# A change to a kernel

A Trainium2 kernel in Tile. Each change is traced through the code before it is run; then its result is given, and at the end why.

## The inputs

From the reference program:

~~~python
D_MODEL = 1024
BATCH = 1
SEQ = 1024
DEPTH = 1
CTX_LEN = 256
GRID_W = 64
LRU_WIDTH = 512
LRU_HEADS = 8
LRU_HEAD_DIM = LRU_WIDTH // LRU_HEADS
LRU_CONV_W = 4
LRU_CONV_LEFT = 2
LRU_C = 8.0
MLA_HEADS = 8
QK_NOPE_DIM = 64
QK_ROPE_DIM = 32
QK_HEAD_DIM = QK_NOPE_DIM + QK_ROPE_DIM
V_HEAD_DIM = 64
Q_LORA_RANK = 256
KV_LORA_RANK = 128
MLA_WIDTH = MLA_HEADS * V_HEAD_DIM
MLA_SCALE = QK_HEAD_DIM ** -0.5
ROPE_PAIRS_PER_AXIS = QK_ROPE_DIM // 4
ROPE_BASE = 10000.0
Q_BLOCK = 128
MIX_WIDTH = LRU_WIDTH + MLA_WIDTH
OFF_GATE = LRU_WIDTH
OFF_CQ = 2 * LRU_WIDTH
OFF_CKV = OFF_CQ + Q_LORA_RANK
OFF_KR = OFF_CKV + KV_LORA_RANK
IN_PROJ_WIDTH = OFF_KR + QK_ROPE_DIM
D_FF = 2816
FFN_CONV_W = 3
FFN_CONV_LEFT = 1
N_MOD = 6
NORM_EPS = 1e-6
kernel_name = "hybrid_rglru_mla_convffn_dit_layer"
~~~

The reference program's inputs, by name, type and shape:

~~~text
x: float32 [1, 1024, 1024]
c: float32 [1, 1024]
ctx: float32 [1, 256, 1024]
c_ctx: float32 [1024]
w_mod: float32 [1, 1024, 6144]
b_mod: float32 [1, 6144]
g_pre_mix: float32 [1, 1024]
g_post_mix: float32 [1, 1024]
g_pre_ffn: float32 [1, 1024]
g_post_ffn: float32 [1, 1024]
w_in: float32 [1, 1024, 1440]
lru_conv_w: float32 [1, 4, 512]
lru_conv_b: float32 [1, 512]
lru_w_a: float32 [1, 2, 8, 64, 64]
lru_b_a: float32 [1, 2, 512]
lru_w_x: float32 [1, 2, 8, 64, 64]
lru_b_x: float32 [1, 2, 512]
lru_lambda: float32 [1, 2, 512]
mla_g_q: float32 [1, 256]
mla_w_uq: float32 [1, 256, 768]
mla_g_kv: float32 [1, 128]
mla_w_ukv: float32 [1, 128, 1024]
w_out: float32 [1, 1024, 1024]
ffn_w_up: float32 [1, 1024, 5632]
ffn_conv_w: float32 [1, 3, 5632]
ffn_conv_b: float32 [1, 5632]
ffn_w_down: float32 [1, 2816, 1024]
~~~

## The kernel

This version passes the check below. Parts that the changes do not touch are left out, as marked.

~~~python
from contextlib import ExitStack
import concourse.bass as bass
import concourse.tile as tile
from concourse import mybir
from concourse._compat import with_exitstack
F32 = mybir.dt.float32
F32R = mybir.dt.float32r
AF = mybir.ActivationFunctionType
ALU = mybir.AluOpType
AX = mybir.AxisListType
PSUM = bass.MemoryType.PSUM
D = 1024
SEQ = 1024
# ... lines 14 to 19 left out
TOKW = 416
# ... lines 21 to 28 left out
def hybrid_layer_kernel(ctx: ExitStack, tc: tile.TileContext, A, out, dump=None):
    nc = tc.nc
    V, S, G, T = nc.vector, nc.scalar, nc.gpsimd, nc.tensor
    cst = ctx.enter_context(tc.tile_pool(name="cst", bufs=1))
    sp_ = ctx.enter_context(tc.tile_pool(name="sp", bufs=4))
    lp = ctx.enter_context(tc.tile_pool(name="lp", bufs=30))
    wp = ctx.enter_context(tc.tile_pool(name="wp", bufs=5))
    rp_ctx = ExitStack()
    rp = rp_ctx.enter_context(tc.tile_pool(name="rp", bufs=12, reuse_waits="tile"))
    cnt = [0]
    def L(dt=F32, shape=(128, 1024)):
        cnt[0] += 1
        return lp.tile(list(shape), dt, tag="L", name=f"l{cnt[0]}")
    def W(dt=F32, shape=(128, 1024)):
        cnt[0] += 1
        return wp.tile(list(shape), dt, tag="W", name=f"w{cnt[0]}")
    def R(dt=F32, shape=(128, 1280)):
        cnt[0] += 1
        return rp.tile(list(shape), dt, tag="R", name=f"r{cnt[0]}")
    def C(shape, dt=F32):
        cnt[0] += 1
        return cst.tile(list(shape), dt, name=f"c{cnt[0]}")
    def f(ap):
        return ap.bitcast(F32)
    def copy(e, o, i):
        if e == "a":
            S.activation(o, i, AF.Copy)
        elif e == "v":
            V.tensor_copy(o, i)
        else:
            G.tensor_scalar(out=o, in0=i, scalar1=1.0, scalar2=1.0, op0=ALU.mult, op1=ALU.mult)
    def lo(e, o, src, hi):
        (V if e == "v" else G).tensor_tensor(o, src, f(hi), ALU.subtract)
    def split(src, hi, lo_, eh, el):
        copy(eh, hi, src)
        lo(el, lo_, src, hi)
    tc_ms = ctx.enter_context(tc.manual_schedule())
    pk = C([128, NPK])
    nc.sync.dma_start(out=pk, in_=A["pk"])
    ident = C([128, 128])
    nc.sync.dma_start(out=ident, in_=A["ident"])
    ropet = C([128, 2, 8, 32])
    nc.sync.dma_start(out=ropet, in_=A["rope"].rearrange("p (c t d) -> p c t d", c=2, t=8))
    ones = C([128, 128])
    V.memset(ones, 1.0)
    def P(name, i=0, n=None):
        o, w = _OFF[name]
        n = w - i if n is None else n
        return pk[:, o + i:o + i + n]
    def rstd_of(dst, ss, n, inv):
        cnt[0] += 1
        vt = sp_.tile([128, 2, 10], F32, tag="rs", name=f"rs{cnt[0]}")
        v, t = vt[:, 0, 0:n], vt[:, 1, 0:n]
        V.tensor_scalar(out=v, in0=ss, scalar1=inv, scalar2=EPS, op0=ALU.mult, op1=ALU.add)
        S.activation(t, v, AF.Sqrt)
        V.reciprocal(out=dst, in_=t)
        V.tensor_tensor(t, dst, dst, ALU.mult)
        V.scalar_tensor_tensor(out=t, in0=t, scalar=-0.5, in1=v, op0=ALU.mult, op1=ALU.mult)
        V.scalar_tensor_tensor(out=dst, in0=t, scalar=1.5, in1=dst, op0=ALU.add, op1=ALU.mult)
    sil = C([128, 16])
# ... lines 89 to 98 left out
    def load_x(i):
        t = xt[i] = W()
        src = A["ctx"][i * 128:(i + 1) * 128, :] if i < 2 else A["x"][(i - 2) * 128:(i - 1) * 128, :]
        nc.sync.dma_start(out=t, in_=src)
    pe_ctx = ExitStack()
    ps0 = pe_ctx.enter_context(tc.tile_pool(name="ps0", bufs=1, space=PSUM, reuse_waits="tile"))
    def mod_raw(b, kp):
        col = (1024 if b < 2 else 0) + (b % 2) * 512
        raw = L(F32, (128, 2, 512))
# ... lines 108 to 115 left out
    def h_stats(g):
        for i in (2 * g, 2 * g + 1):
            junk = W()
            S.activation(junk, xt[i], AF.Square, accum_out=ss[:, i:i + 1])
        sl = slice(2 * g, 2 * g + 2)
        rstd_of(rs[:, sl], ss[:, sl], 2, 1.0 / D)
        for i in (2 * g, 2 * g + 1):
            V.tensor_scalar(out=xt[i], in0=xt[i], scalar1=rs[:, i:i + 1], scalar2=None, op0=ALU.mult)
    def h_tr(g):
        px = px_of[g] = ps0.tile([128, 8, 256], F32, tag="px", name=f"px{g}", bufs=1)
# ... lines 126 to 128 left out
    def h_mod(g):
        px = px_of[g]
        s = 1 if g == 0 else 0
        for kq in range(2):
            if g == 0:
                hhi["c", kq], hlo["c", kq] = L(F32R, (128, 4, 256)), L(F32R, (128, 4, 256))
            else:
                half = (g - 1) // 2
# ... lines 137 to 139 left out
            tmp = L(F32, (128, 4, 256))
# ... lines 141 to 157 left out
    def load_tok(i):
        t = L(F32, (128, 2, TOKW))
        nc.sync.dma_start(out=t, in_=A["w_tok"][:, i * 2 * TOKW:(i + 1) * 2 * TOKW].rearrange("p (k n) -> p k n", k=2))
        wtr.append(t)
    def split_tok(i):
        h_, l_ = R(F32R, (128, 2, TOKW)), R(F32R, (128, 2, TOKW))
        split(wtr[i], h_, l_, "g", "v")
        wt_hi.append(h_)
        wt_lo.append(l_)
    def mod_out(b, mm):
        rows = L(F32, (128, 512))
        S.activation(rows, mm, AF.Copy)
        pt = ps0.tile([128, 4, 128], F32, tag="po", name=f"mt{b}", bufs=2)
        for m in range(4):
            T.transpose(pt[:, m, :], rows[:, m * 128:(m + 1) * 128], ident)
        tlo = C([128, 4, 2])
        V.tensor_copy(tlo, pt[:, :, 2:4])
        V.tensor_tensor(modv[:, b // 2, (b % 2) * 4:(b % 2) * 4 + 4, :], pt[:, :, 0:2], tlo, ALU.add)
    order = [(b, kp) for b in range(4) for kp in range(4)]
    AHEAD = 6
    pend = {q: mod_raw(*q) for q in order[:AHEAD]}
    late = None
    for n, (b, kp) in enumerate(order):
        if kp == 0:
            mm = ps0.tile([128, 512], F32, tag="mm", name=f"mm{b}", bufs=2)
        raw = pend.pop((b, kp))
        hi, lw = L(F32R, (128, 2, 512)), L(F32R, (128, 2, 512))
        split(raw, hi, lw, "a", "v")
        for j in range(2):
            k = kp * 2 + j
            T.matmul(mm, cs[:, k, :], hi[:, j, :], start=(k == 0), stop=False)
            T.matmul(mm, cs[:, k, :], lw[:, j, :], start=False, stop=(k == 7))
# ... lines 190 to 204 stand in the diff
        if kp == 3:
            late = (b, mm)
    mod_out(*late)
    a1 = C([128, 8, 2])
    s1 = C([128, 8, 2])
    bsc = P("bmod", 0, 8)[:, :, None].to_broadcast([128, 8, 2])
    bsh = P("bmod", 8, 8)[:, :, None].to_broadcast([128, 8, 2])
    gpm = P("gpm")[:, :, None].to_broadcast([128, 8, 2])
# ... lines 213 to 225 stand in the diff
        for k in range(8):
            a_hi, a_lo = h_rng(hhi, k, t0, 128), h_rng(hlo, k, t0, 128)
            b_hi, b_lo = wt_hi[k // 2][:, k % 2, :], wt_lo[k // 2][:, k % 2, :]
            T.matmul(po, a_hi, b_hi, start=(k == 0), stop=False)
            T.matmul(po, a_hi, b_lo, start=False, stop=False)
            T.matmul(po, a_lo, b_hi, start=False, stop=(k == 7))
        if i % 2 == 0:
# ... lines 233 to 244 stand in the diff
        def load(k):
# ... lines 246 to 255 stand in the diff
                acc[0] = r
                (G if e == "g" else V).tensor_scalar(out=r, in0=r, scalar1=c, scalar2=1.0, op0=ALU.mult, op1=ALU.mult)
            elif e == "g":
                G.tensor_scalar(out=r, in0=r, scalar1=c, scalar2=1.0, op0=ALU.mult, op1=ALU.mult)
                G.tensor_tensor(acc[0], acc[0], r, ALU.add)
            else:
                V.scalar_tensor_tensor(out=acc[0], in0=r, scalar=c, in1=acc[0], op0=ALU.mult, op1=ALU.add)
        def end():
# ... lines 264 to 271 stand in the diff
                T.matmul(po, ones, acc[0][:, cols], start=True, stop=True)
                if n < 2:
                    x = acc[0][:, cols].rearrange("p (k n) -> p k n", k=4)
# ... lines 275 to 291 stand in the diff
            load_x(2 * g + 4)
            load_x(2 * g + 5)
            h_stats(g + 2)
        if g < 4:
            h_tr(g + 1)
# ... lines 297 to 307 stand in the diff
    CH3 = ((0, 512), (512, 512), (1024, 256))
    def load_w(src):
        t = W()
        nc.sync.dma_start(out=t, in_=src)
        return t
    def prep_w(raw, eh, el):
        hi, lw = W(F32R), W(F32R)
        split(raw, hi, lw, eh, el)
        return hi, lw
    def proj(w, chunks, name):
        hi, lw = w
        po = ps1.tile([128, 1536], F32, tag="big", name=name, bufs=2)
        for k in range(8):
            wh, wl = hi[:, k * 128:(k + 1) * 128], lw[:, k * 128:(k + 1) * 128]
            for t0, n in chunks:
                T.matmul(po[:, t0:t0 + n], wh, h_rng(hhi, k, t0, n), start=(k == 0), stop=False)
            for t0, n in chunks:
                T.matmul(po[:, t0:t0 + n], wh, h_rng(hlo, k, t0, n), start=False, stop=False)
            for t0, n in chunks:
                T.matmul(po[:, t0:t0 + n], wl, h_rng(hhi, k, t0, n), start=False, stop=(k == 7))
        return po
    nl, sp, z, z2, q = (C([128, 8]) for _ in range(5))
    V.tensor_scalar(out=nl, in0=P("lam"), scalar1=-1.0, scalar2=None, op0=ALU.mult)
    V.tensor_tensor(z, nl, P("lam"), ALU.max)
    S.activation(z, z, AF.Exp, scale=-1.0)
    V.tensor_scalar(out=sp, in0=z, scalar1=2.0, scalar2=None, op0=ALU.add)
    V.reciprocal(out=sp, in_=sp)
    V.tensor_tensor(z, z, sp, ALU.mult)
    V.tensor_tensor(z2, z, z, ALU.mult)
    V.tensor_scalar(out=q, in0=z2, scalar1=1.0 / 15, scalar2=None, op0=ALU.mult)
    for d in (13, 11, 9, 7, 5, 3):
        V.scalar_tensor_tensor(out=q, in0=q, scalar=1.0 / d, in1=z2, op0=ALU.add, op1=ALU.mult)
    V.scalar_tensor_tensor(out=q, in0=q, scalar=1.0, in1=z, op0=ALU.add, op1=ALU.mult)
    V.tensor_scalar(out=nl, in0=nl, scalar1=0.0, scalar2=None, op0=ALU.max)
    V.scalar_tensor_tensor(out=sp, in0=q, scalar=2.0, in1=nl, op0=ALU.mult, op1=ALU.add)
    n8, n16, p8 = (C([128, 8]) for _ in range(3))
    V.tensor_scalar(out=n8, in0=sp, scalar1=-8.0, scalar2=None, op0=ALU.mult)
    V.tensor_scalar(out=n16, in0=sp, scalar1=-16.0, scalar2=None, op0=ALU.mult)
    V.tensor_scalar(out=p8, in0=sp, scalar1=8.0, scalar2=None, op0=ALU.mult)
    wg = {}
    def load_wg(m):
        raw = L(F32, (128, 4, 128))
        nc.sync.dma_start(out=raw, in_=A["wg"][:, m * 512:(m + 1) * 512].rearrange("p (i n) -> p i n", i=4))
        t = L(F32R, (128, 2, 4, 128))
        split(raw, t[:, 0], t[:, 1], "g", "g")
        wg[m] = t
    SEG = ((0, SEQ), (SEQ, CTX))
    xc, xch, xcl = {}, {}, {}
    def conv(m, po):
        xr = R()
        S.activation(xr, po[:, 0:NTOK], AF.Copy)
        x = xc[m] = R()
        cw = [P("cw", m * 4 + k, 1) for k in range(4)]
        G.tensor_scalar(out=x, in0=xr, scalar1=cw[2], scalar2=P("cb", m, 1), op0=ALU.mult, op1=ALU.add)
        for o, n in SEG:
            for k, d in ((0, -2), (1, -1), (3, 1)):
                a, b = (o - d, o + n) if d < 0 else (o, o + n - d)
                V.scalar_tensor_tensor(out=x[:, a:b], in0=xr[:, a + d:b + d], scalar=cw[k], in1=x[:, a:b],
                                       op0=ALU.mult, op1=ALU.add)
        xch[m], xcl[m] = R(F32R), R(F32R)
        split(x, xch[m], xcl[m], "g", "v")
    def gate(m, d, g):
        wh, wl = wg[m][:, 0, d * 2 + g, :], wg[m][:, 1, d * 2 + g, :]
        po = ps1.tile([128, 1536], F32, tag="big", name=f"pg{m}{d}{g}", bufs=2)
        for a, n in CH3:
            T.matmul(po[:, a:a + n], wh, xch[m][:, a:a + n], start=True, stop=False)
        for a, n in CH3:
            T.matmul(po[:, a:a + n], wh, xcl[m][:, a:a + n], start=False, stop=False)
        for a, n in CH3:
            T.matmul(po[:, a:a + n], wl, xch[m][:, a:a + n], start=False, stop=True)
# ... lines 378 to 387 stand in the diff
        au = []
        for d in range(2):
            r, i = ri[d]
            c = slice(d * 4 + m, d * 4 + m + 1)
            a, a2 = R(), R()
            S.activation(a, r, AF.Exp, scale=n8[:, c])
            S.activation(a2, r, AF.Exp, scale=n16[:, c])
            S.activation(r, r, AF.Tanh, scale=p8[:, c])
            G.tensor_tensor(i, i, xc[m], ALU.mult)
            V.scalar_tensor_tensor(out=a2, in0=a2, scalar=1.0, in1=r, op0=ALU.add, op1=ALU.mult)
            au.append((a, a2, i, r))
        return au
    def scans(m, au):
        for a, a2, i, h in au:
            S.activation(a2, a2, AF.Sqrt)
        hs = []
        for d in range(2):
            a, a2, i, h = au[d]
            V.tensor_tensor(i, a2, i, ALU.mult)
            if d == 0:
                V.tensor_tensor_scan(out=h[:, SEQ:], data0=a[:, SEQ:], data1=i[:, SEQ:], initial=0.0, op0=ALU.mult, op1=ALU.add)
                V.tensor_tensor_scan(out=h[:, :SEQ], data0=a[:, :SEQ], data1=i[:, :SEQ], initial=h[:, NTOK - 1:NTOK],
                                     op0=ALU.mult, op1=ALU.add)
            else:
                V.tensor_tensor_scan(out=h[:, SEQ:][:, ::-1], data0=a[:, SEQ:][:, ::-1], data1=i[:, SEQ:][:, ::-1],
                                     initial=0.0, op0=ALU.mult, op1=ALU.add)
# ... lines 414 to 443 stand in the diff
            for r in range(2):
# ... lines 445 to 502 stand in the diff
        for i in range(8):
            T.transpose(pt[:, i * 128:(i + 1) * 128], tok_of(i)[:, k * 128:(k + 1) * 128], ident)
        h_, l_ = L(F32R), L(F32R)
        S.activation(h_, pt, AF.Copy, scale=P("gq", k, 1))
# ... lines 507 to 566 stand in the diff
    def prep_steps(h):
        st = []
        def q_():
            QH[h] = (L(F32R), L(F32R))
            copy("a", QH[h][0][0:96], qt[h][0:96])
        def ql(c):
            lo("g", QH[h][1][0:96, c], qt[h][0:96, c], QH[h][0][0:96, c])
        st += [q_, lambda: ql(slice(0, 512)), lambda: ql(slice(512, 1024))]
        kh, kl = KT[h % 2]
        p, r = h // 2, slice(64 * (h % 2), 64 * (h % 2) + 64)
        src = {}
        def k_():
            if h % 2:
                src["k"] = R()
                copy("g", src["k"][0:64, 0:SEQ], kraw[p][r])
                copy("g", src["k"][0:64, SEQ:], kctx[r, p, :])
        def kh_():
            for a, n in SEG:
                x = src["k"][0:64, a:a + n] if h % 2 else (kraw[p][r] if a == 0 else kctx[r, p, :])
                src[a] = x
                copy("a", kh[0:64, a:a + n], x)
        def kl_(a, n):
            o = 0 if a < SEQ else SEQ
            lo("g", kl[0:64, a:a + n], src[o][:, a - o:a - o + n], kh[0:64, a:a + n])
        st += [k_, kh_, lambda: kl_(0, 512), lambda: (kl_(512, 512), kl_(SEQ, CTX))]
        def v_(ps):
            if h not in VS:
                VS[h] = R(F32R, (128, 5, 2, 128))
            for i in ps:
                x = vraw[i][:, :, h * 64:(h + 1) * 64]
                split(x, VS[h][:, i, :, 0:64], VS[h][:, i, :, 64:128], "a", "g")
        st += [lambda: v_((0, 1, 2)), lambda: v_((3, 4))]
        return st
# ... lines 600 to 602 left out
    ymla = {}
    CK = ((0, 512), (512, 512), (1024, 256))
    UN = ((0, 4), (4, 4), (8, 2))
    stat = C([128, 4, 8])
# ... lines 607 to 611 left out
        (qh, ql), (kh, kl) = QH[h], KT[h % 2]
# ... lines 613 to 616 left out
        V.tensor_reduce(out=stat[:, i % 4, c:c + 1], in_=ps[:, :n], op=ALU.min, axis=AX.X)
    def smax(i):
        st = stat[:, i % 4, :]
        V.tensor_reduce(out=st[:, 3:4], in_=st[:, 0:3], op=ALU.min, axis=AX.X)
    def softmax(i):
        st = stat[:, i % 4, :]
        p = pt_[i] = R()
        for c, (a, n) in enumerate(CK):
            S.activation(p[:, a:a + n], sc.pop((i, c))[:, :n], AF.Exp, scale=-1.0, bias=st[:, 3:4],
                         accum_out=st[:, 4 + c:5 + c])
    def norm_p(i):
        st, p = stat[:, i % 4, :], pt_[i]
        V.tensor_reduce(out=st[:, 7:8], in_=st[:, 4:7], op=ALU.add, axis=AX.X)
        V.reciprocal(out=st[:, 7:8], in_=st[:, 7:8])
        for a, n in ((0, 512), (512, 768)):
            G.tensor_scalar(out=p[:, a:a + n], in0=p[:, a:a + n], scalar1=st[:, 7:8], scalar2=1.0, op0=ALU.mult, op1=ALU.mult)
    def t_unit(i, u):
        j, e = divmod(i, 2)
        c0, n = UN[u]
        if (j, u) not in PH:
            if u < 2:
                PH[j, u] = (L(F32R, (128, 4, 256)), L(F32R, (128, 4, 256)))
            else:
                x = W(F32R, (128, 2, 2, 256))
                PH[j, u] = (x[:, 0], x[:, 1])
        hi, lw = (x[:, :, e * 128:(e + 1) * 128] for x in PH[j, u])
        ps = ps3.tile([128, 4, 128], F32, tag="t", name=f"t{i}_{u}", bufs=2)
        for c in range(n):
            T.transpose(ps[:, c, :], pt_[i][:, (c0 + c) * 128:(c0 + c + 1) * 128], ident)
        S.activation(hi, ps[:, 0:n, :], AF.Copy)
        V.tensor_tensor(lw, ps[:, 0:n, :], f(hi), ALU.subtract)
    def pv(j, part):
        h, q = j // 4, j % 4
        if part == 0:
            OT[j] = ps3.tile([128, 256], F32, tag="o", name=f"o{j}", bufs=1)
        o = OT[j]
        for c in range(5 * part, 5 * part + 5):
            u = 0 if c < 4 else (1 if c < 8 else 2)
            hi, lw = (x[:, c - UN[u][0], :] for x in PH[j, u])
            v = VS[h][:, c // 2, c % 2, :]
            T.matmul(o, v, hi, start=(c == 0), stop=False)
            T.matmul(o, v, lw, start=False, stop=(c == 9))
        if part == 1:
            if (h, q) in ((0, 0), (2, 0), (4, 0), (6, 0)):
                ymla[h // 2] = L()
            r = slice(64 * (h % 2), 64 * (h % 2) + 64)
            y = ymla[h // 2][r, q * 256:(q + 1) * 256]
            S.activation(y, o[64:128], AF.Copy)
            V.tensor_tensor(y, o[0:64], y, ALU.add)
    for st in prep_steps(0):
        st()
    steps = []
    for i in range(NT + 4):
# ... lines 670 to 687 left out
        if steps and i % 8 < 7:
            for _ in range(2 if i % 8 >= 5 else 1):
                if steps:
                    steps.pop()()
    pe_ctx.close()
    if dump:
        dump("mla", [ymla[p] for p in range(4)])
    x1_d = ctx.enter_context(tc.tile_pool(name="x1d", bufs=1, space=bass.MemoryType.DRAM)).tile([SEQ, D], F32, name="x1")
    a2 = C([128, 8])
    s2 = C([128, 8])
    V.tensor_tensor(a2, mod2[:, 0, :], P("bmod", 16, 8), ALU.add)
    V.scalar_tensor_tensor(out=a2, in0=a2, scalar=1.0, in1=P("gpf"), op0=ALU.add, op1=ALU.mult)
    V.tensor_tensor(s2, mod2[:, 1, :], P("bmod", 24, 8), ALU.add)
    pe_ctx = ExitStack()
    ps4 = pe_ctx.enter_context(tc.tile_pool(name="ps4", bufs=2, space=PSUM, reuse_waits="tile"))
    wo = []
    for k in range(8):
        raw = W()
        nc.sync.dma_start(out=raw, in_=A["w_out"][k * 128:(k + 1) * 128, :])
# ... lines 707 to 715 stand in the diff
    yhl = {}
    def y_half(hf):
        for k in range(8):
            t = yhl[k] = R(F32R, (128, 2, 512))
            split(ysrc[k][:, hf * 512:(hf + 1) * 512], t[:, 0], t[:, 1], "a", "g")
    def out_tile(i):
        po = ps4.tile([128, 1024], F32, tag="o", name=f"po{i}", bufs=2)
        t = slice((i % 4) * 128, (i % 4) * 128 + 128)
        for k in range(8):
            yh, yl = yhl[k][:, 0, t], yhl[k][:, 1, t]
            for w, st, en in ((yh, k == 0, False), (yl, False, k == 7)):
                for n in range(2):
                    T.matmul(po[:, n * 512:(n + 1) * 512], w, wo[k][0][:, n * 512:(n + 1) * 512], start=st, stop=en)
                if st or w is yh:
# ... lines 730 to 732 left out
    def resid(i, po):
        junk = W()
        c = slice(i, i + 1)
        xr = L()
        nc.sync.dma_start(out=xr, in_=A["x"][i * 128:(i + 1) * 128, :])
        S.activation(junk, po, AF.Square, accum_out=ssy[:, c])
        rstd_of(rsy[:, c], ssy[:, c], 1, 1.0 / D)
        z = L()
        V.scalar_tensor_tensor(out=z, in0=po, scalar=rsy[:, c], in1=gt1, op0=ALU.mult, op1=ALU.mult)
        V.tensor_tensor(z, z, xr, ALU.add)
        nc.sync.dma_start(out=x1_d[i * 128:(i + 1) * 128, :], in_=z)
        S.activation(xr, z, AF.Square, accum_out=ssx[:, c])
        rstd_of(rsx[:, c], ssx[:, c], 1, 1.0 / D)
# ... lines 746 to 755 stand in the diff
                for kp in (2 * kq, 2 * kq + 1):
                    h2h[hf, kp], h2l[hf, kp] = L(F32R, (128, 2, 512)), L(F32R, (128, 2, 512))
            tmp = W(F32, (128, 4, 256))
# ... lines 759 to 767 stand in the diff
                split(tmp[:, 2 * j:2 * j + 2, :], h2h[hf, kp][:, :, o:o + 256], h2l[hf, kp][:, :, o:o + 256], "g", "v")
# ... lines 769 to 774 stand in the diff
        if i % 4 == 3:
            h2_group(i // 2 - 1)
            h2_group(i // 2)
    pe_ctx.close()
    if dump:
        dump("h2", [h2h[0, 1], h2l[0, 1], h2h[1, 3], h2l[1, 3]])
    rp_ctx.close()
    NP = FF // 128
    fp = ctx.enter_context(tc.tile_pool(name="fp", bufs=15, reuse_waits="tile"))
    ps5 = ctx.enter_context(tc.tile_pool(name="ps5", bufs=2, space=PSUM, reuse_waits="tile"))
    def Fp(dt=F32, shape=(128, 1024)):
        cnt[0] += 1
        return fp.tile(list(shape), dt, tag="F", name=f"f{cnt[0]}")
    def up(w, j):
        hi, lw = w
        po = ps5.tile([128, 1024], F32, tag="u", name=f"u{j}", bufs=2)
        for k in range(8):
            wh, wl = hi[:, k * 128:(k + 1) * 128], lw[:, k * 128:(k + 1) * 128]
            for x, hh, st, en in ((wh, h2h, k == 0, False), (wh, h2l, False, False), (wl, h2h, False, k == 7)):
# ... lines 794 to 799 left out
        S.activation(x, po, AF.Identity, scale=cw[1], bias=P("fcb", j, 1))
        V.scalar_tensor_tensor(out=x[:, 1:], in0=po[:, :-1], scalar=cw[0], in1=x[:, 1:], op0=ALU.mult, op1=ALU.add)
        V.scalar_tensor_tensor(out=x[:, :-1], in0=po[:, 1:], scalar=cw[2], in1=x[:, :-1], op0=ALU.mult, op1=ALU.add)
        return x
    y2 = [None] * 8
    def prep_dn(j):
        raw = Fp()
        nc.sync.dma_start(out=raw, in_=A["w_dn"][j * 128:(j + 1) * 128, :])
        h_, l_ = Fp(F32R), Fp(F32R)
        split(raw, h_, l_, "a", "g")
        return h_, l_
    def down(js, act, wd, last, fin):
        for i in range(8):
# ... lines 813 to 819 left out
            if y2[i] is None:
                y2[i] = L()
                copy("v", y2[i], po)
            else:
                V.tensor_tensor(y2[i], po, y2[i], ALU.add)
            if last:
                fin(i)
    ssf, rsf = C([128, 8]), C([128, 8])
    def fin(i):
        c = slice(i, i + 1)
        xr = Fp()
        nc.sync.dma_start(out=xr, in_=x1_d[i * 128:(i + 1) * 128, :])
        junk = Fp()
        S.activation(junk, y2[i], AF.Square, accum_out=ssf[:, c])
        rstd_of(rsf[:, c], ssf[:, c], 1, 1.0 / D)
        V.scalar_tensor_tensor(out=y2[i], in0=y2[i], scalar=rsf[:, c], in1=gt2, op0=ALU.mult, op1=ALU.mult)
        G.tensor_tensor(y2[i], y2[i], xr, ALU.add)
        nc.sync.dma_start(out=out[i * 128:(i + 1) * 128, :], in_=y2[i])
    tiles_ = [(j, e) for j in range(NP) for e in range(2)]
    ws = prep_w(load_w(A["w_up"][0]), "a", "v")
    raw = load_w(A["w_up"][NP])
# ... lines 841 to 846 stand in the diff
            ws = prep_w(raw, "a", "v")
        if n + 2 < len(tiles_):
            jj, ee = tiles_[n + 2]
            raw = load_w(A["w_up"][jj + ee * NP])
        if n % 4 == 0 and todo:
            down(todo, act, wd, False, None)
# ... lines 853 to 858 stand in the diff
            wd[j] = prep_dn(j)
        else:
            S.activation(x, x, AF.Silu)
            V.tensor_tensor(x, x, xu, ALU.mult)
            act[j] = (Fp(F32R), Fp(F32R))
# ... lines 864 to 873 stand in the diff
    g = {k: np.asarray(v) for k, v in inputs.items()}
    f32 = np.float32
    def fm(v, n):
        return np.ascontiguousarray(v.reshape(n, 128).T)
    pk = np.zeros((128, NPK), f32)
    def put(name, v):
        o, w = _OFF[name]
# ... lines 881 to 908 left out
    row, col = (t // 64).astype(f32), (t % 64).astype(f32)
# ... lines 910 to 913 left out
    rope = np.stack([cos, sin]).reshape(2, 8, 128, 32).transpose(2, 0, 1, 3)
# ... lines 915 to 923 left out
        "w_fm": tiles(w_in[:, :1024]),
# ... lines 925 to 945 left out
~~~

## The check

Each version is built for the chip and then run in the instruction-level simulator with its race detector on. The run must end, and the outputs must be finite and agree with the reference within bounds. A version can fail by a data race, a semaphore race, a deadlock, NaN or inf, wrong values, a read of memory that it has not written, or a refusal by the build. The simulator fills memory that was never written with NaN and refuses most reads of bytes that still belong to an earlier tile. Tile gives a tile its slot at its first write; tiles of one tag take their slots in the order in which the code first writes them, while other ready work may be reordered; a deadlock over slots is found when the kernel is built.

## Change 1, to the kernel above

~~~diff
--- before.py
+++ after.py
@@ -190,15 +190,15 @@
         if n + AHEAD < len(order):
             q = order[n + AHEAD]
             pend[q] = mod_raw(*q)
-        elif n + AHEAD < len(order) + 4:
-            load_tok(n + AHEAD - len(order))
-        if n == 3:
+        if n in (3, 4, 5, 6):
+            load_tok(n - 3)
+        if n in (9, 10, 11, 12):
+            split_tok(n - 9)
+        if n == 7:
             h_stats(0)
             h_tr(0)
-            load_x(2)
-            load_x(3)
-        if n == 9:
-            h_stats(1)
+        if n + AHEAD >= len(order) and n + AHEAD < len(order) + 2:
+            load_x(n + AHEAD - len(order) + 2)
         if late and kp == 1:
             mod_out(*late)
             late = None
@@ -213,13 +213,13 @@
     V.tensor_tensor(a1, modv[:, 0], bsc, ALU.add)
     V.scalar_tensor_tensor(out=a1, in0=a1, scalar=1.0, in1=gpm, op0=ALU.add, op1=ALU.mult)
     V.tensor_tensor(s1, modv[:, 1], bsh, ALU.add)
-    for i in range(4):
-        split_tok(i)
+    h_stats(1)
     ssq = C([128, 10])
     ssk = C([128, 10])
     rsq = C([128, 10])
     rsk = C([128, 10])
     tokraw = {}
+    junk = C([128, 384], mybir.dt.bfloat16)
     def tok_tile(i):
         t0 = SEQ + i * 128 if i < 2 else (i - 2) * 128
         po = ps0.tile([128, TOKW], F32, tag="po", name=f"po{i}", bufs=2)
@@ -233,12 +233,10 @@
             tokraw[i // 2] = L(F32, (128, 2, TOKW))
         raw = tokraw[i // 2][:, i % 2, :]
         S.activation(raw, po, AF.Copy)
-        junk = R()
         S.activation(junk[:, 0:256], raw[:, 0:256], AF.Square, accum_out=ssq[:, i:i + 1])
         S.activation(junk[:, 256:384], raw[:, 256:384], AF.Square, accum_out=ssk[:, i:i + 1])
     mod2 = C([128, 2, 8])
-    row_d = [ctx.enter_context(tc.tile_pool(name=f"rowd{i}", bufs=1, space=bass.MemoryType.DRAM)).tile([1, D], F32, name=f"row{i}")
-             for i in range(2)]
+    rows_bc = {}
     def mod_steps(n, e, page, psum):
         col = (4, 3, 2, 5)[n]
         raws, acc = {}, {}
@@ -246,10 +244,8 @@
             raws[k] = page()
             nc.sync.dma_start(out=raws[k][:, :D], in_=A["w_mod"][k * 128:(k + 1) * 128, col * 1024:(col + 1) * 1024])
         def step(k):
-            if k == 0:
-                load(0)
-            if k < 7:
-                load(k + 1)
+            for j in ((0, 1) if k == 0 else (k + 1,) if k < 7 else ()):
+                load(j)
             c = sil[:, 2 * k:2 * k + 1]
             r = raws.pop(k)[:, :D]
             if k == 0:
@@ -264,8 +260,9 @@
             if n >= 2:
                 row, gr = page(), page()
                 r0 = 2 * (n - 2)
-                nc.sync.dma_start(out=row[0:1, :D], in_=A["rows"][r0:r0 + 1, :])
-                nc.sync.dma_start(out=gr[0:1, :D], in_=A["rows"][r0 + 1:r0 + 2, :])
+                nc.sync.dma_start(out=row, in_=A["rows"][r0:r0 + 1, :].to_broadcast([128, D]))
+                nc.sync.dma_start(out=gr, in_=A["rows"][r0 + 1:r0 + 2, :].to_broadcast([128, D]))
+                rows_bc[n - 2] = row
             for a in range(2):
                 po = psum()
                 cols = slice(a * 512, (a + 1) * 512)
@@ -275,17 +272,13 @@
                     V.tensor_tensor(x, po.rearrange("p (k n) -> p k n", k=4), ident[:, None, :].to_broadcast([128, 4, 128]), ALU.mult)
                     V.tensor_reduce(out=mod2[:, n, a * 4:(a + 1) * 4], in_=x, op=ALU.add, axis=AX.X)
                 else:
-                    V.tensor_tensor(row[0:1, cols], po[0:1, :], row[0:1, cols], ALU.add)
-                    V.tensor_tensor(row[0:1, cols], row[0:1, cols], gr[0:1, cols], ALU.mult)
-            if n >= 2:
-                nc.sync.dma_start(out=row_d[n - 2], in_=row[0:1, :D])
+                    V.tensor_tensor(row[:, cols], po, row[:, cols], ALU.add)
+                    V.tensor_tensor(row[:, cols], row[:, cols], gr[:, cols], ALU.mult)
         return [lambda k=k: step(k) for k in range(8)] + [end]
     def ps_small():
         cnt[0] += 1
         return ps0.tile([128, 512], F32, tag="po", name=f"pm{cnt[0]}", bufs=2)
-    m0, m1, m2 = (mod_steps(n, e, R, ps_small) for n, e in ((0, "v"), (1, "g"), (2, "v")))
-    mod_todo = [x for p in zip(m0, m1) for x in p] + m2
-    mod_todo.reverse()
+    m0, m1 = (mod_steps(n, e, R, ps_small) for n, e in ((0, "v"), (1, "g")))
     h_mod(0)
     for g in range(5):
         if g < 3:
@@ -297,11 +290,9 @@
             h_mod(g + 1)
         for i in (2 * g, 2 * g + 1):
             tok_tile(i)
-            for _ in range(3):
-                if mod_todo:
-                    mod_todo.pop()()
-    while mod_todo:
-        mod_todo.pop()()
+            if i >= 1:
+                m0[i - 1]()
+                m1[i - 1]()
     pe_ctx.close()
     pe_ctx = ExitStack()
     ps1 = pe_ctx.enter_context(tc.tile_pool(name="ps1", bufs=2, space=PSUM, reuse_waits="tile"))
@@ -378,10 +369,11 @@
         r = R()
         S.activation(r, po[:, 0:NTOK], AF.Sigmoid, bias=P("bx" if g else "ba", d * 4 + m, 1))
         return r
-    gg, ysum = {}, {}
-    def gelu(m, po):
-        gg[m] = L()
-        S.activation(gg[m], po[:, :SEQ], AF.Gelu_apprx_tanh)
+    ysum = {}
+    def gated(m, po):
+        g = R()
+        S.activation(g[:, :SEQ], po[:, :SEQ], AF.Gelu_apprx_tanh)
+        V.tensor_tensor(ysum[m], ysum[m], g[:, :SEQ], ALU.mult)
     def gates(m):
         return [(gate(m, d, 0), gate(m, d, 1)) for d in range(2)]
     def coefs(m, ri):
@@ -414,30 +406,8 @@
                 V.tensor_tensor_scan(out=h[:, :SEQ][:, ::-1], data0=a[:, :SEQ][:, ::-1], data1=i[:, :SEQ][:, ::-1],
                                      initial=h[:, SEQ:SEQ + 1], op0=ALU.mult, op1=ALU.add)
             hs.append(h)
-        h = hs[0][:, :SEQ]
-        G.tensor_tensor(h, h, hs[1][:, :SEQ], ALU.add)
-        ysum[m] = gg[m]
-        V.tensor_tensor(gg[m], gg[m], h, ALU.mult)
-    order = [0, 4, 1, 5, 2, 6, 3, 7]
-    ws = prep_w(load_w(A["w_fm"][0]), "a", "v")
-    raw = load_w(A["w_fm"][4])
-    for n, m in enumerate(order):
-        po = proj(ws, CH3 if m < 4 else CH3[:2], f"pf{m}")
-        if n < 7:
-            ws = prep_w(raw, "a", "v")
-            if n < 6:
-                raw = load_w(A["w_fm"][order[n + 2]])
-        if m < 4:
-            load_wg(m)
-            conv(m, po)
-            if m:
-                au = coefs(m - 1, gates(m - 1))
-        else:
-            gelu(m - 4, po)
-            if m > 4:
-                scans(m - 5, au)
-    rstd_of(rsq, ssq, 10, 1.0 / 256)
-    rstd_of(rsk, ssk, 10, 1.0 / 128)
+        ysum[m] = L()
+        G.tensor_tensor(ysum[m], hs[0][:, :SEQ], hs[1][:, :SEQ], ALU.add)
     def rope(dst, src, cos, sin, t1, t2):
         V.tensor_tensor(t1, src, cos, ALU.mult)
         for e in range(2):
@@ -445,58 +415,81 @@
                 o, i = slice(16 * r + 8 * e, 16 * r + 8 * e + 8), slice(16 * r + 8 * (1 - e), 16 * r + 8 * (1 - e) + 8)
                 V.tensor_tensor(t2[..., o], src[..., i], sin[..., o], ALU.mult)
         V.tensor_tensor(dst, t1, t2, ALU.add)
-    kt = L(F32, (128, 10, 96))
-    G.memset(kt[:, :, 0:64], 0.0)
+    def tok_of(i):
+        i = i + 2 if i < 8 else i - 8
+        return tokraw[i // 2][:, i % 2, :]
     kt1, kt2 = C([128, 2, 32]), C([128, 2, 32])
-    for p in range(5):
-        raw = tokraw[p]
-        for j in range(2):
-            i = 2 * p + j
-            V.tensor_scalar(out=raw[:, j, 256:384], in0=raw[:, j, 256:384], scalar1=rsk[:, i:i + 1], scalar2=None, op0=ALU.mult)
-            if p:
-                V.tensor_scalar(out=raw[:, j, 0:256], in0=raw[:, j, 0:256], scalar1=rsq[:, i:i + 1], scalar2=None, op0=ALU.mult)
-        if p == 0:
-            V.tensor_copy(kt[:, 8:10, 64:96], raw[:, :, 384:416])
+    kt = []
+    def tok_norm():
+        rstd_of(rsq, ssq, 10, 1.0 / 256)
+        rstd_of(rsk, ssk, 10, 1.0 / 128)
+        k_ = L(F32, (128, 10, 96))
+        kt.append(k_)
+        G.memset(k_[:, :, 0:64], 0.0)
+        for p in range(5):
+            raw = tokraw[p]
+            for j in range(2):
+                i = 2 * p + j
+                V.tensor_scalar(out=raw[:, j, 256:384], in0=raw[:, j, 256:384], scalar1=rsk[:, i:i + 1], scalar2=None, op0=ALU.mult)
+                if p:
+                    V.tensor_scalar(out=raw[:, j, 0:256], in0=raw[:, j, 0:256], scalar1=rsq[:, i:i + 1], scalar2=None, op0=ALU.mult)
+            if p == 0:
+                V.tensor_copy(k_[:, 8:10, 64:96], raw[:, :, 384:416])
+            else:
+                t = 2 * (p - 1)
+                rope(k_[:, t:t + 2, 64:96], raw[:, :, 384:416], ropet[:, 0, t:t + 2, :], ropet[:, 1, t:t + 2, :], kt1, kt2)
+    ckl_ = []
+    def ckv_t():
+        hi, lw, cx = L(F32R), L(F32R), L(F32R, (128, 2, 256))
+        ckl_.extend((hi, lw, cx))
+        for c0, n in ((0, 4), (4, 4), (8, 2)):
+            pt = ps1.tile([128, 512], F32, tag="sm", name=f"ck{c0}", bufs=2)
+            for i in range(n):
+                T.transpose(pt[:, i * 128:(i + 1) * 128], tok_of(c0 + i)[:, 256:384], ident)
+            w = n * 128
+            o = slice(c0 * 128, c0 * 128 + w)
+            h_, l_ = (hi[:, o], lw[:, o]) if c0 < 8 else (cx[:, 0, :], cx[:, 1, :])
+            S.activation(h_, pt[:, :w], AF.Copy, scale=P("gkv"))
+            V.scalar_tensor_tensor(out=l_, in0=pt[:, :w], scalar=P("gkv"), in1=f(h_), op0=ALU.mult, op1=ALU.subtract)
+    def ck(e, a, n):
+        return ckl_[e][:, a:a + n] if a < SEQ else ckl_[2][:, e, a - SEQ:a - SEQ + n]
+    order = [0, 1, 2, 4, 3, 5, 6, 7]
+    after = {1: 0, 2: 1, 3: 2, 5: 3}
+    ws = prep_w(load_w(A["w_fm"][0]), "a", "v")
+    raw = load_w(A["w_fm"][1])
+    for n, m in enumerate(order):
+        po = proj(ws, CH3 if m < 4 else CH3[:2], f"pf{m}")
+        if n < 7:
+            ws = prep_w(raw, "g", "v")
+            if n < 6:
+                raw = load_w(A["w_fm"][order[n + 2]])
+        if m < 4:
+            load_wg(m)
+            conv(m, po)
         else:
-            t = 2 * (p - 1)
-            rope(kt[:, t:t + 2, 64:96], raw[:, :, 384:416], ropet[:, 0, t:t + 2, :], ropet[:, 1, t:t + 2, :], kt1, kt2)
-    scans(3, coefs(3, gates(3)))
+            gated(m - 4, po)
+        if m in after:
+            au = coefs(after[m], gates(after[m]))
+            if m == 5:
+                tok_norm()
+            scans(after[m], au)
+        if m == 6:
+            ckv_t()
+            raw = load_w(A["w_ukv"])
+            wkh, wkl = prep_w(raw, "g", "g")
     pe_ctx.close()
     pe_ctx = ExitStack()
     ps2 = pe_ctx.enter_context(tc.tile_pool(name="ps2", bufs=4, space=PSUM, reuse_waits="tile"))
     def PB(shape=(128, 1024)):
         cnt[0] += 1
         return ps2.tile(list(shape), F32, tag="b2", name=f"pb{cnt[0]}", bufs=4)
-    def tok_of(i):
-        i = i + 2 if i < 8 else i - 8
-        return tokraw[i // 2][:, i % 2, :]
-    wuq, wukv = [], []
+    wuq = []
     for k in range(2):
-        raw = W(F32, (128, 768))
+        raw = L(F32, (128, 768))
         nc.sync.dma_start(out=raw, in_=A["w_uq"][:, k * 768:(k + 1) * 768])
         h_, l_ = L(F32R, (128, 768)), L(F32R, (128, 768))
-        split(raw, h_, l_, "a", "g")
+        split(raw, h_, l_, "g", "g")
         wuq.append((h_, l_))
-    raw = W()
-    nc.sync.dma_start(out=raw, in_=A["w_ukv"])
-    wkh, wkl = L(F32R), L(F32R)
-    split(raw, wkh, wkl, "a", "g")
-    ckh, ckl = R(F32R), R(F32R)
-    KT = [(R(F32R), R(F32R)) for _ in range(2)]
-    for c0, n in ((0, 8), (8, 2)):
-        pt = PB()
-        for i in range(n):
-            T.transpose(pt[:, i * 128:(i + 1) * 128], tok_of(c0 + i)[:, 256:384], ident)
-        o, w = c0 * 128, n * 128
-        S.activation(ckh[:, o:o + w], pt[:, :w], AF.Copy, scale=P("gkv"))
-        V.scalar_tensor_tensor(out=ckl[:, o:o + w], in0=pt[:, :w], scalar=P("gkv"), in1=f(ckh[:, o:o + w]),
-                               op0=ALU.mult, op1=ALU.subtract)
-        pt = PB()
-        for i in range(n):
-            T.transpose(pt[0:96, i * 128:(i + 1) * 128], kt[:, c0 + i, :], ident)
-        for kh, kl in KT:
-            S.activation(kh[64:96, o:o + w], pt[64:96, :w], AF.Copy)
-            V.tensor_tensor(kl[64:96, o:o + w], pt[64:96, :w], f(kh[64:96, o:o + w]), ALU.subtract)
     cqh, cql = [], []
     for k in range(2):
         pt = PB()
@@ -507,60 +500,85 @@
         V.scalar_tensor_tensor(out=l_, in0=pt, scalar=P("gq", k, 1), in1=f(h_), op0=ALU.mult, op1=ALU.subtract)
         cqh.append(h_)
         cql.append(l_)
-    vraw = []
-    for p in range(5):
+    vraw = {}
+    def values(p):
         pv = PB((128, 2, 512))
         for j in range(2):
-            t = slice((2 * p + j) * 128, (2 * p + j) * 128 + 128)
-            T.matmul(pv[:, j, :], ckh[:, t], wkh[:, 512:], start=True, stop=False)
-            T.matmul(pv[:, j, :], ckh[:, t], wkl[:, 512:], start=False, stop=False)
-            T.matmul(pv[:, j, :], ckl[:, t], wkh[:, 512:], start=False, stop=True)
-        v = L(F32, (128, 2, 512))
+            t = (2 * p + j) * 128
+            T.matmul(pv[:, j, :], ck(0, t, 128), wkh[:, 512:], start=True, stop=False)
+            T.matmul(pv[:, j, :], ck(0, t, 128), wkl[:, 512:], start=False, stop=False)
+            T.matmul(pv[:, j, :], ck(1, t, 128), wkh[:, 512:], start=False, stop=True)
+        v = vraw[p] = L(F32, (128, 2, 512))
         copy("a" if p % 2 else "v", v, pv)
-        vraw.append(v)
     kctx = L(F32, (128, 4, 256))
-    kraw = []
-    for p in range(4):
+    kraw = {}
+    def keys(p):
         pk_, pc = PB(), PB()
         m = slice(p * 128, (p + 1) * 128)
         for a, n in CH3:
             o = pk_[:, a:a + n] if a < SEQ else pc[:, 0:n]
-            T.matmul(o, wkh[:, m], ckh[:, a:a + n], start=True, stop=False)
-            T.matmul(o, wkh[:, m], ckl[:, a:a + n], start=False, stop=False)
-            T.matmul(o, wkl[:, m], ckh[:, a:a + n], start=False, stop=True)
-        v = L()
+            T.matmul(o, wkh[:, m], ck(0, a, n), start=True, stop=False)
+            T.matmul(o, wkh[:, m], ck(1, a, n), start=False, stop=False)
+            T.matmul(o, wkl[:, m], ck(0, a, n), start=False, stop=True)
+        v = kraw[p] = L()
         copy("v", v, pk_)
         copy("a", kctx[:, p, :], pc[:, 0:256])
-        kraw.append(v)
-    qt = []
+    qt = {}
     qs = W(F32, (128, 2, 8, 32))
     q1, q2 = qs[:, 0], qs[:, 1]
-    for half in range(2):
-        qr = []
-        for i in range(4 * half, 4 * half + 4):
-            pq = PB((128, 2, 512))
-            t = slice(i * 128, (i + 1) * 128)
-            for n in range(2):
-                m = slice(n * 384, (n + 1) * 384)
-                for k in range(2):
-                    T.matmul(pq[:, n, 0:384], cqh[k][:, t], wuq[k][0][:, m], start=(k == 0), stop=False)
-                    T.matmul(pq[:, n, 0:384], cqh[k][:, t], wuq[k][1][:, m], start=False, stop=False)
-                    T.matmul(pq[:, n, 0:384], cql[k][:, t], wuq[k][0][:, m], start=False, stop=(k == 1))
-            q = L(F32, (128, 8, 96))
-            S.activation(q.rearrange("p (n h) d -> p n (h d)", n=2), pq[:, :, 0:384], AF.Copy, scale=-(96.0 ** -0.5))
-            cs_, sn_ = (ropet[:, c, i, None, :].to_broadcast([128, 8, 32]) for c in range(2))
-            rope(q[:, :, 64:96], q[:, :, 64:96], cs_, sn_, q1, q2)
-            qr.append(q)
-        for h in range(8):
-            if half == 0:
-                qt.append(L())
+    qr = {}
+    def queries(i):
+        pq = PB((128, 2, 512))
+        t = slice(i * 128, (i + 1) * 128)
+        for n in range(2):
+            m = slice(n * 384, (n + 1) * 384)
+            for k in range(2):
+                T.matmul(pq[:, n, 0:384], cqh[k][:, t], wuq[k][0][:, m], start=(k == 0), stop=False)
+                T.matmul(pq[:, n, 0:384], cqh[k][:, t], wuq[k][1][:, m], start=False, stop=False)
+                T.matmul(pq[:, n, 0:384], cql[k][:, t], wuq[k][0][:, m], start=False, stop=(k == 1))
+        q = qr[i] = L(F32, (128, 8, 96))
+        S.activation(q.rearrange("p (n h) d -> p n (h d)", n=2), pq[:, :, 0:384], AF.Copy, scale=-(96.0 ** -0.5))
+        cs_, sn_ = (ropet[:, c, i, None, :].to_broadcast([128, 8, 32]) for c in range(2))
+        rope(q[:, :, 64:96], q[:, :, 64:96], cs_, sn_, q1, q2)
+    def q_trans(half, h):
+        if half == 0:
+            qt[h] = L()
+        pt = PB()
+        for j in range(4):
+            T.transpose(pt[0:96, j * 128:(j + 1) * 128], qr[4 * half + j][:, h, :], ident)
+        copy("a" if h % 2 else "v", qt[h][0:96, half * 512:(half + 1) * 512], pt[0:96, 0:512])
+    KT = [(R(F32R), R(F32R)) for _ in range(2)]
+    def k_rope():
+        for c0, n in ((0, 8), (8, 2)):
+            o, w = c0 * 128, n * 128
             pt = PB()
-            for j in range(4):
-                T.transpose(pt[0:96, j * 128:(j + 1) * 128], qr[j][:, h, :], ident)
-            copy("a" if h % 2 else "v", qt[h][0:96, half * 512:(half + 1) * 512], pt[0:96, 0:512])
+            for i in range(n):
+                T.transpose(pt[0:96, i * 128:(i + 1) * 128], kt[0][:, c0 + i, :], ident)
+            for kh, kl in KT:
+                S.activation(kh[64:96, o:o + w], pt[64:96, :w], AF.Copy)
+                V.tensor_tensor(kl[64:96, o:o + w], pt[64:96, :w], f(kh[64:96, o:o + w]), ALU.subtract)
+    for p in range(5):
+        values(p)
+    for i in range(4):
+        queries(i)
+    keys(0)
+    keys(1)
+    for h in range(4):
+        q_trans(0, h)
+    queries(4)
+    queries(5)
+    for h in range(4, 8):
+        q_trans(0, h)
+    queries(6)
+    queries(7)
+    keys(2)
+    k_rope()
+    for h in range(8):
+        q_trans(1, h)
+    keys(3)
     pe_ctx.close()
     if dump:
-        dump("y", [gg[m] for m in range(4)])
+        dump("y", [ysum[m] for m in range(4)])
     pe_ctx = ExitStack()
     ps3 = pe_ctx.enter_context(tc.tile_pool(name="ps3", bufs=1, space=PSUM, reuse_waits="tile"))
     QH, VS = {}, {}
@@ -707,9 +725,7 @@
         h_, l_ = L(F32R), L(F32R)
         split(raw, h_, l_, "a", "g")
         wo.append((h_, l_))
-    gt1 = L()
-    nc.sync.dma_start(out=gt1, in_=row_d[0].to_broadcast([128, D]))
-    ysrc = [gg[m] for m in range(4)] + [ymla[p] for p in range(4)]
+    ysrc = [ysum[m] for m in range(4)] + [ymla[p] for p in range(4)]
     ssy, rsy, ssx, rsx = (C([128, 8]) for _ in range(4))
     h2h, h2l = {}, {}
     xn = {}
@@ -746,10 +762,10 @@
         V.tensor_scalar(out=xr, in0=z, scalar1=rsx[:, c], scalar2=None, op0=ALU.mult)
         xn[i] = xr
     def h2_group(g):
-        px = ps4.tile([128, 8, 256], F32, tag="px", name=f"qx{g}", bufs=1)
+        px = [ps4.tile([128, 4, 256], F32, tag="px", name=f"qx{g}{q}", bufs=2) for q in range(2)]
         for i in (2 * g, 2 * g + 1):
             for k in range(8):
-                T.transpose(px[:, k, (i % 2) * 128:(i % 2) * 128 + 128], xn[i][:, k * 128:(k + 1) * 128], ident)
+                T.transpose(px[k // 4][:, k % 4, (i % 2) * 128:(i % 2) * 128 + 128], xn[i][:, k * 128:(k + 1) * 128], ident)
         hf, o = g // 2, (g % 2) * 256
         for kq in range(2):
             if g % 2 == 0:
@@ -759,9 +775,9 @@
             for j in range(4):
                 k = kq * 4 + j
                 if j < 2:
-                    S.activation(tmp[:, j, :], px[:, k, :], AF.Identity, scale=a2[:, k:k + 1], bias=s2[:, k:k + 1])
+                    S.activation(tmp[:, j, :], px[kq][:, j, :], AF.Identity, scale=a2[:, k:k + 1], bias=s2[:, k:k + 1])
                 else:
-                    V.tensor_scalar(out=tmp[:, j, :], in0=px[:, k, :], scalar1=a2[:, k:k + 1], scalar2=s2[:, k:k + 1],
+                    V.tensor_scalar(out=tmp[:, j, :], in0=px[kq][:, j, :], scalar1=a2[:, k:k + 1], scalar2=s2[:, k:k + 1],
                                     op0=ALU.mult, op1=ALU.add)
             for j in range(2):
                 kp = 2 * kq + j
@@ -769,6 +785,10 @@
     y_half(0)
     for i in range(8):
         po = out_tile(i)
+        if i == 0:
+            for st in mod_steps(2, "v", L, lambda: ps4.tile([128, 1024], F32, tag="px", name="pm2", bufs=2)[:, 0:512]):
+                st()
+            gt1 = rows_bc[0]
         if i == 3:
             y_half(1)
         resid(i, po)
@@ -841,6 +861,8 @@
     act, wd = {}, {}
     todo = None
     GR = 2
+    m3 = mod_steps(3, "v", L, lambda: ps5.tile([128, 1024], F32, tag="u", name="pm3", bufs=2)[:, 0:512])
+    m3.reverse()
     for n, (j, e) in enumerate(tiles_):
         po = up(ws, j + e * NP)
         if n + 1 < len(tiles_):
@@ -853,6 +875,8 @@
             for q in todo:
                 del act[q], wd[q]
             todo = None
+        if n >= 8 and n % 4 == 3 and m3:
+            m3.pop()()
         x = conv3(j + e * NP, po)
         if e == 0:
             xu = x
@@ -864,10 +888,7 @@
             split(x, act[j][0], act[j][1], "a", "v")
             if j % GR == GR - 1:
                 todo = list(range(j - GR + 1, j + 1))
-    for st in mod_steps(3, "v", Fp, lambda: ps5.tile([128, 1024], F32, tag="u", name="pm3", bufs=2)[:, 0:512]):
-        st()
-    gt2 = L()
-    nc.sync.dma_start(out=gt2, in_=row_d[1].to_broadcast([128, D]))
+    gt2 = rows_bc[1]
     down(todo, act, wd, True, fin)
 def _layout(inputs):
     import numpy as np
~~~

### Trace

1. The hunks in order.
- Modulation loop: `load_tok` moves to n=3..6, `split_tok` to n=9..12, `h_stats(0)` and `h_tr(0)` to n=7, `load_x(2)` and `load_x(3)` to n=10, 11. Tags L, R, W, `px`, `rs`.
- `h_stats(1)` moves after the loop. `junk` becomes a bf16 constant of 768 bytes.
- `mod_steps`: `row` and `gr` become 128-partition broadcasts, `row` kept in `rows_bc`; the DRAM rows go.
- Token loop: only `m0` and `m1` run, one step each per tile.
- `gelu` becomes `gated`; `ysum[m]` is a new L tile; the projection order is 0,1,2,4,3,5,6,7. `tok_norm` and `ckv_t` run inside that loop (`sm` in ps1, three new L tiles, `wkh`/`wkl` in W).
- ps2 phase: values, queries, keys and transposes are reordered; `k_rope` comes late.
- ps4: `px` becomes two 2-bank buffers; `m2` runs at i=0.
- ps5: `m3` is spread over the FFN with L pages; `gt2 = rows_bc[1]`.

2. Modulation loop. `load_tok` fills `wtr[0..3]` at n=3..6 and `split_tok(0..3)` reads them at n=9..12, so the writer precedes the reader. `n + AHEAD - len(order) + 2` gives 2 at n=10 and 3 at n=11; `h_stats(1)` reads `xt[2]` and `xt[3]` later. L holds about 6 prefetched pages, a few hi/lo pages and 4 token pages, well under 30.

3. `junk` in bf16: is the accumulation low precision? `accum_out=ssq[:, i:i + 1]` comes from `C([128, 10])`, which is F32; only the discarded output is bf16. Repeated writes come from ScalarE alone and Tile orders them. For space, the pools take 30·4096 + 5·4096 + 12·5120 = 204800 bytes. The constants cannot be totalled with `NPK` and lines 89-98 left out, and growth is 768 bytes.

4. `m0`/`m1`: tiles i=1..9 call indices 0..8, that is eight steps and `end`. `wt_hi`/`wt_lo` hold 8 of 12 R slots. After step 0 of both, 4 more are held, and `load(2)` asks for a 13th. Does that stop? The VectorE or Pool operation that consumes `raws[1]` does not depend on `load(2)`, so it frees the slot. It closes.

5. Projection loop, L count. `hhi`/`hlo` hold 16 for the sequence and 4 for the context, and `tokraw` 5, making 25.
- m=0: `load_wg` peaks at 27 and settles at 26.
- m=1: peak 28; `gates(0)` frees `wg[0]`, `ysum[0]` makes 27.
- m=2: peak 29, settling at 28.
- m=4: `gated(0)` reads `ysum[0]`, already written.
- m=3: peak 30. Its projection is the last reader of the context tiles, so 4 slots come free.
- m=5: 25−4 = 21, plus `ysum` 4 and `kt` 1, gives 26.
- m=6: `ckv_t` adds 3, giving 29.

It fits. `ysum[1]`, `ysum[2]`, `ysum[3]` are written at m=2, 3, 5, before `gated` reads them at m=5, 6, 7.

6. ps1 banks: `big` is 6144 bytes, 3 banks, twice; `sm` is 1 bank, twice; 8 in all. The Trainium skill's PSUM page gives 8 banks of 2 KiB, so this closes. At m=6, W needs `ws` of m=7 (2), `raw` (1), `wkh` and `wkl` (2), making 5 once the m=6 weights are released by their matmuls.

7. ps2 phase, L live tiles in code order. After `proj` of m=7 the `hhi`/`hlo` tiles are free. After the `cqh`/`cql` transposes `tokraw` is free. What remains when `values(0..4)`, `queries(0..3)`, `keys(0)` and `keys(1)` are done:
- `ysum`: 4, read again only in `y_half`.
- `kt[0]`: 1, read in `k_rope`, later.
- `ckl_`: 3, read in `keys(2)` and `keys(3)`, later.
- `wuq`: 4, and `cqh`/`cql`: 4, read up to `queries(7)`.
- `vraw`: 5, and `kctx`: 1, read by attention.
- `kraw`: 2.
- `qr[0..3]`: 4, read by `q_trans(0, h)` up to h=7.

The total is 28. `q_trans(0, 0)` and `q_trans(0, 1)` take 29 and 30 through `qt[h] = L()`. `qt[2]` is the 31st.

8. Can later work free a slot? The previous code gives a calibration. At its half 0 it held `gg` 4, `wuq` 4, `cq` 4, `vraw` 5, `kctx` 1, `kraw` 4, `qr` 4 = 26, and `qt[0..3]` made 30. `qt[4]` was also the 31st. There the next four PSUM tiles were `pt` for heads 4, 5, 6, 7, and tag `b2` has `bufs=4`. All four could be transposed without any copy, so the last readers of `qr[0..3]` ran and released 4 L slots for `qt[4..7]`. It fitted exactly.

9. The same test on the new order. With `qt[2]` blocked, the next `b2` tiles are, in code order, `pt` of heads 2 and 3, then `pq` of `queries(4)` and `queries(5)`. These fill the 4 buffers.
- `pt` of heads 2 and 3 is released only by `copy` into `qt[2]` and `qt[3]`, which need L slots.
- `pq` of queries 4 and 5 is released only by `S.activation(q.rearrange(...), pq[:, :, 0:384], ...)` into `qr[4]` and `qr[5]`, whose L slots come after `qt[3]`.
- The transposes of heads 4 to 7, which would free `qr[0..3]`, need the fifth `b2` tile.
- `queries(6)`, `queries(7)`, `keys(2)`, `k_rope` and `keys(3)`, the last readers of `wuq`, `cqh`, `ckl_` and `kt`, need still later `b2` tiles.

Every holder of a free-able L slot waits for `b2`, and every `b2` buffer waits for L. First writes within each tag follow code order, so reordering other ready work does not help.

10. How wide is the shortfall? To have heads 4..7 occupy the four PSUM buffers, `qt[0..3]` and `qr[4..5]` must already have slots: 28 + 4 + 2 = 34 against 30. An error of one or two in the count would not save it. The temporary `raw` of `wuq` and the `hhi` tiles were already taken as released.

11. Out projection: `wo` 16, `ysum` and `ymla` 8, plus 3 pages for `m2` give 27 L slots. `o` takes 4 banks, `px` two of 2 banks, 8 together. `rows_bc[0]` is written in `end` before `gt1` is read. At i=7, `wo` 16, `gt1` 1, `h2` 8, `xn` 4 and `z` 1 make 30. It fits.

12. FFN: n = 11, 15, ..., 43 is 9 trips for 9 items, so `rows_bc[1]` exists before `gt2`. L holds `h2` 16, `y2` 8, up to 3 for `m3` and 2 from `conv3` (`x` and `xu`), 29. This closes too.

13. Weighing. The ordering, banks, names and spaces examined close, with the constant pool's total unseen. The cycle between tag L of `lp` and tag `b2` of `ps2`, met at `qt[2]` in `q_trans(0, 2)`, follows from slot counts and holds on any schedule. Slot deadlocks are found at build time, so it is met before any numeric check. The forecast is a deadlock.

Verdict before the run: it deadlocks (chance of passing: 5 in 100).

### Result

The version deadlocked.

~~~text
DeadlockException: Deadlock detected!
Tile l319_2215 (needed by I-2221, InstTensorCopy from kernel.py::57) is waiting for a slot of tag 'L' of pool 'lp' (bufs=30); all of that tag's slots are held by l206_1271, l224_1441, l246_1669, l261_1805, l262_1858, l266_1916, l267_1917, l268_1918, l274_2002, l275_2003, l277_2008, l278_2009, l280_2021, l281_2022, l283_2034, l284_2035, l285_2038, l292_2051, l294_2060, l296_2069, l298_2078, l300_2087, l302_2102, l304_2123, l306_2144, l308_2165, l311_2184, l314_2198, l315_2201, l317_2208.
Tile pb328_2272 (needed by I-2273, InstMatmult from kernel.py::548) is waiting for a slot of tag 'b2' of pool 'ps2' (bufs=4); all of that tag's slots are held by pb320_2216, pb322_2223, pb323_2229, pb325_2250.
If the tiles on a line above must be live at the same time, raise bufs= for their tag or give some of them another tag.
  line 963, in kernel: with tile.TileContext(nc) as tc:
~~~

## Trying a fix

Steps 7 to 9 of the trace found this. In the message `l319` is `qt[2]`; the 30 slots include `l302`, `l304`, `l306`, `l308` for `qr[0..3]`, and `pb320`, `pb322`, `pb323`, `pb325` are the `pt` of heads 2 and 3, whose copies are blocked, and the `pq` of `queries(4)`, `queries(5)`. Slots of tag R are idle there.

~~~diff
--- before.py
+++ after.py
@@ -537,5 +537,5 @@
                 T.matmul(pq[:, n, 0:384], cqh[k][:, t], wuq[k][1][:, m], start=False, stop=False)
                 T.matmul(pq[:, n, 0:384], cql[k][:, t], wuq[k][0][:, m], start=False, stop=(k == 1))
-        q = qr[i] = L(F32, (128, 8, 96))
+        q = qr[i] = R(F32, (128, 8, 96))
         S.activation(q.rearrange("p (n h) d -> p n (h d)", n=2), pq[:, :, 0:384], AF.Copy, scale=-(96.0 ** -0.5))
         cs_, sn_ = (ropet[:, c, i, None, :].to_broadcast([128, 8, 32]) for c in range(2))
@@ -568,8 +568,8 @@
     queries(4)
     queries(5)
+    queries(6)
+    queries(7)
     for h in range(4, 8):
         q_trans(0, h)
-    queries(6)
-    queries(7)
     keys(2)
     k_rope()
~~~

With `qr` in R, tag L holds 24 tiles before `qt` and 28 after `qt[3]`. Queries 4 to 7 then need no L slot, and their matmuls release 8, so `qt[4..7]` and `kraw[2..3]` end at 26. R reaches at most 8 `qr` plus 4 `KT`, exactly 12. The main risk is a later fault that the build had not reached, in attention, the out projection or the FFN; those counts appear to close, but some lines are left out. Chance of passing: 77 in 100.

The patched version passed the check.

The run confirms that `qr` in R, with `queries(6)` and `queries(7)` moved up, cures the slot deadlock; the patched version was not run on a chip. Neither hunk was tested alone. Given up are the alternation of those two queries with the transposes and spare R slots. The forecast's "end at 26" is a ceiling: `k_rope` and `keys(3)` release `kt` and `ckl_`, leaving 22.

## Why change 1 failed

The deciding rule, from the code's `bufs` and the message, is that a tag's next first write waits for a release, and here each tag's release waits on the other tag. Before the change, all keys and the `kt` transposes ran before the queries, and `ckh` and `ckl` lay in R. So 26 L tiles plus `qt[0..3]` made 30, and the transposes that release `qr` fitted in `b2`.

On a chip. The build stops while the instructions are being ordered, so no program exists and nothing reaches a chip.

The trace in hindsight. Step 9 decided it, on the count of step 7; both hold. Step 5's 16 sequence tiles rest on left-out lines of `h_mod`, and step 3 leaves the constants' total open. The patched version passed, so the later phases of steps 11 and 12 also closed in the build and the run, and no second fault was hidden behind the first. Step 10's shortfall of four applies to slots of tag L with `qr` kept there; moving `qr` to R takes its tiles out of that count.

To carry over. When a change reorders producers and consumers over two slot-limited tags, list the live tiles of a tag at each first write that needs more slots than the tag has, and check that all remaining readers of one of them can run with the other tag's buffers as then filled.
